# A change to a kernel

A Trainium2 kernel in raw Bass. Each change is traced through the code before it is run; then its result is given, and at the end why.

## The inputs

From the reference program:

~~~python
D_MODEL = 2048
BATCH = 1
SEQ = 256
DEPTH = 2
DEC_BATCH = 8
DEC_SEQ = 8
PAST_LEN = 256
PAGE_SIZE = 128
N_EVEN = (DEPTH + 1) // 2
N_ODD = DEPTH // 2
W_LRU = D_MODEL // 2
H_LRU = 16
BLK_LRU = W_LRU // H_LRU
CONV_LRU = 4
LRU_C = 8.0
H_ATT = 8
DV = (D_MODEL // 2) // H_ATT
DH = DV // 2
W_ATT = H_ATT * DV
W_IN_EVEN = 3 * W_ATT + 2 * W_LRU
W_OUT_EVEN = W_ATT + W_LRU
W_SC = D_MODEL
SC_CONV = 3
D_FF = 4 * D_MODEL
ROPE_THETA = 10000.0
RMS_EPS = 1e-6
Q_BLOCK = 128
NEG_INF = -1e30
kernel_name = "hybrid_rglru_diffattn_shortconv_decode_step"
~~~

The reference program's inputs, by name, type and shape:

~~~text
x_prompt: float32 [1, 256, 2048]
x_sample: float32 [8, 8, 2048]
cache_k: float32 [1, 20, 128, 8, 128]
cache_v: float32 [1, 20, 128, 8, 128]
state_lru_h: float32 [1, 8, 1024]
state_lru_conv: float32 [1, 8, 3, 1024]
state_sconv: float32 [1, 8, 2, 2048]
page_table: int32 [8, 2]
c_prompt: float32 [1, 2048]
c_sample: float32 [8, 2048]
norm_mix: float32 [2, 2048]
norm_mlp: float32 [2, 2048]
ada_mix_w: float32 [2, 2048, 6144]
ada_mix_b: float32 [2, 6144]
ada_mlp_w: float32 [2, 2048, 6144]
ada_mlp_b: float32 [2, 6144]
mlp_w1: float32 [2, 2048, 8192]
mlp_w2: float32 [2, 8192, 2048]
w_in_even: float32 [1, 2048, 5120]
w_out_even: float32 [1, 2048, 2048]
lru_conv_w: float32 [1, 4, 1024]
lru_conv_b: float32 [1, 1024]
lru_wa: float32 [1, 16, 64, 64]
lru_ba: float32 [1, 16, 64]
lru_wx: float32 [1, 16, 64, 64]
lru_bx: float32 [1, 16, 64]
lru_lam: float32 [1, 1024]
q_norm: float32 [1, 64]
k_norm: float32 [1, 64]
lambda_q1: float32 [1, 64]
lambda_k1: float32 [1, 64]
lambda_q2: float32 [1, 64]
lambda_k2: float32 [1, 64]
subln: float32 [1, 128]
w_in_odd: float32 [1, 2048, 6144]
sconv_w: float32 [1, 3, 2048]
w_out_odd: float32 [1, 2048, 2048]
~~~

## The kernel

This version passes the check below. Parts that the changes do not touch are left out, as marked.

~~~python
from contextlib import ExitStack, contextmanager
import numpy as np
import concourse.bass as bass
from concourse import mybir
F32 = mybir.dt.float32
F32R = mybir.dt.float32r
I32 = mybir.dt.int32
ALU = mybir.AluOpType
ACT = mybir.ActivationFunctionType
AX_X = mybir.AxisListType.X
P = 128
D = 2048
KT = D // P
SEQ, NB, DS = 256, 8, 8
TS = NB * DS
T = SEQ + TS
NC = 1 + NB
# ... lines 18 to 94 left out
        self.base, self.off = 0, 0
# ... lines 96 to 102 left out
def looped(eng, lo, hi, per):
    if hi - lo == 1:
        yield lo
        return
    before = [(t, t.base, t.off) for t in per]
    with eng.Fori(lo, hi) as i:
        for t, base, off in before:
            t.base, t.off = base + i * per[t], off - lo * per[t]
        yield i
    for t, base, off in before:
        added = t.off - (off - lo * per[t])
        assert added == per[t], f"a turn adds {added}, not {per[t]}"
        t.base, t.off = base, off + (hi - lo) * per[t]
def trunk_kernel(nc, A, O):
    with ExitStack() as ctx:
# ... lines 118 to 126 left out
        def new(name, shape, dt=F32):
            return at(name, region(4 * int(np.prod(shape[1:]))), shape, dt)
        def sem(name):
            return ctx.enter_context(nc.semaphore(name))
        TILE = 4 * T
        xT = new("xT", [P, KT, T])
        RH = region(2 * KT * TILE)
        h_hi = at("h_hi", RH, [P, KT, T], F32R)
        h_lo = at("h_lo", RH + KT * TILE, [P, KT, T], F32R)
        RU = region(2 * KT * TILE)
        u_hi = at("u_hi", RU, [P, KT, T], F32R)
        u_lo = at("u_lo", RU + KT * TILE, [P, KT, T], F32R)
# ... lines 139 to 147 left out
        mod = new("mod", [P, 4, 48, NC])
        rstd = new("rstd", [P, T])
        amp = new("amp", [P, KT, NC])
# ... lines 151 to 173 left out
        RM = region(14848)
        tmp4 = at("tmp4", RM + 4608, [P, 2, 4, T])
        mtmp = at("mtmp", RM + 4608, [P, 2, 2, T])
        sq_sum = at("sq_sum", RM + 9728, [P, 2, T])
        sq_new = at("sq_new", RM + 12288, [P, 2, T])
        x_sq_a = at("x_sq_a", RU + 24 * TILE, [P, 4, 2, T])
        x_sq_b = at("x_sq_b", RM + 4608, [P, 4, 2, T])
# ... lines 181 to 218 left out
        aux = ctx.enter_context(nc.psum_tensor("aux", [P, 2, 512], F32))
# ... lines 220 to 224 left out
        def C(name, rows=P):
            return const[0:rows, COL[name][0]:COL[name][1]]
# ... lines 227 to 255 left out
        x_even, x_odd, x_squared = sems("x_even x_odd x_squared")
# ... lines 257 to 259 left out
        ada_copied, fold_done, mod_ready = sems("ada_copied fold_done mod_ready")
        x_ready = sems("x_ready")
        sq_ready, sq_summed, norm_log, norm_root, h_scaled, h_prompt, h_val, h_hi_ready, h_ready = sems(
            "sq_ready sq_summed norm_log norm_root h_scaled h_prompt h_val h_hi_ready h_ready")
        u_val, u_hi_ready, u_ready = sems("u_val u_hi_ready u_ready")
# ... lines 265 to 281 left out
        stored = sems("stored")
# ... lines 283 to 288 left out
            return W[256 * k:256 * (k + 1), bass.ds(col, GCOLS)].rearrange("(k p) n -> p k n", p=P)
        def ada_burst(W, k, col):
            return W[P * k:P * (k + 4), bass.ds(col, GCOLS)].rearrange("(k p) n -> p k n", p=P)
        ADA = [A["ada_mix_w"][0], A["ada_mlp_w"][0], A["ada_mix_w"][1], A["ada_mlp_w"][1]]
# ... lines 293 to 299 stand in the diff
        @block.sync
        def _(sp):
            K, KW, KN = Tally(), Tally(), Tally()
            def load(src):
                slot = K.off % SLOTS
# ... lines 305 to 317 left out
            def ada_wide(a, g):
                for k in range(8):
                    slot = KW.off % WIDE
# ... lines 321 to 324 left out
            def ada_narrow(a, g, tiles):
                if not (isinstance(KN.now, int) and KN.now == 0):
                    sp.wait_ge(narrow_used, KN.now)
                sp.dma_start(narrow[:, :, :], ada_burst(ADA[a], tiles[0], g * GCOLS)).then_inc(narrow_in, 16)
# ... lines 329 to 413 left out
        def _(pool):
            stores = [0]
            def store(dst, src):
                pool.dma_start(dst, src).then_inc(stored, 16)
# ... lines 418 to 432 left out
            for b in range(NB):
                if b == 1:
                    pool.wait_ge(stored, 64)
# ... lines 436 to 467 left out
            pool.wait_ge(stored, 16 * stores[0])
        @block.scalar
        def _(act):
            K, G, U, AG, AF, AW, AN = Tally(), Tally(), Tally(), Tally(), Tally(), Tally(), Tally()
            N = [0]
            fn = nc.scalar.activation
            def split(n=4):
                for _ in range(n):
                    slot = K.off % SLOTS
                    act.wait_ge(landed[slot], (K.now - slot) * 4 + 16)
                    if not (isinstance(K.now, int) and K.now < SLOTS):
                        act.wait_ge(chunk_used, K.now - 3)
                    fn(w_hi[:, slot], raw[:, slot], ACT.Copy).then_inc(hi_ready, 1)
                    K.up()
            def multiplied(ahead=4):
                act.wait_ge(chunk_used, K.now - ahead)
            def ada_out(wide=False, opening=False):
# ... lines 485 to 492 left out
                fn(ares[:, :], acc, ACT.Copy).then_inc(ada_copied, 1)
# ... lines 494 to 506 left out
            fn(c_th[:, :, :], aux[:, 0, 0:KT * NC].rearrange("p (c k) -> p c k", k=KT), ACT.Tanh, scale=0.5).then_inc(c_tanh, 1)
# ... lines 508 to 539 left out
            def x_pair(k):
                j = 2 * k + 1
                act.wait_ge(setup_t, SETUP_X + j + 1)
                fn(xT[:, j, :], mm[:, (j % 4) // 2, j % 2, 0:T], ACT.Copy).then_inc(x_odd, 1)
                act.wait_ge(x_even, k + 1)
                act.wait_ge(x_odd, k + 1)
                out = x_sq_a[:, k] if k < 4 else x_sq_b[:, k - 4]
                fn(out, xT[:, 2 * k:2 * k + 2, :], ACT.Square).then_inc(x_squared, 1)
# ... lines 548 to 557 left out
                act.wait_ge(sp_val, 2)
                fn(sp8[:, 4], sp8[:, 3], ACT.Ln).then_inc(sp_fn, 1)
            def root():
                act.wait_ge(sq_summed, N[0] + 1)
# ... lines 562 to 589 stand in the diff
                    split()
            def turns_with_ada(n):
                with looped(act, 0, n, {K: 8, AG: 1, AN: 4}):
                    split(6)
                    ada_out()
                    split(2)
            def mlp(last, groups=0):
                def hidden(r, j, ahead=4):
                    multiplied(ahead)
                    fn(mtmp[:, r], mm[:, r, :, 0:T], ACT.Relu).then_inc(relu_out, 1)
                    act.wait_ge(u_val, U.now + 1)
                    fn(u_hi[:, bass.ds(j, 2), :], mtmp[:, r], ACT.Copy).then_inc(u_hi_ready, 1)
                    U.up()
                def block_(ahead):
                    if groups:
                        with looped(act, 0, 4, {K: 8, U: 2, AG: 1, AN: 4}) as i:
                            split()
                            hidden(0, i * 4)
                            split(2)
                            ada_out()
                            split(2)
                            hidden(1, i * 4 + 2)
                        split(6)
                        ada_out()
                        split(2)
                        rounds(5 + ahead)
                    else:
                        with looped(act, 0, 4, {K: 8, U: 2}) as i:
                            split()
                            hidden(0, i * 4)
                            split()
                            hidden(1, i * 4 + 2)
                        rounds(7 + ahead)
                with looped(act, 0, BLOCKS - last, {K: 64, U: 8, AG: groups, AN: 4 * groups}):
                    block_(1)
                if last:
                    block_(0)
# ... lines 627 to 675 left out
            for i in range(17):
# ... lines 677 to 688 left out
                if i != 8:
# ... lines 690 to 693 left out
                    fn(tok[0:TS, 2, cols], tok_bank(n)[0:TS, 2 * P:3 * P], ACT.Copy).then_inc(tok_ready, 1)
                if i % 4 == 3:
                    ada_out(True)
            for h in range(H + 1):
# ... lines 698 to 705 left out
                if h >= 1:
# ... lines 707 to 709 left out
                    fn(p_t[:, (h - 1) % 2], mm[:, 2, (h - 1) % 2, 0:384], ACT.Copy).then_inc(p_pt, 1)
                    act.wait_ge(p_o, h)
                    fn(pj[:, h - 1, 0:SEQ], p_sum((h - 1) % 2), ACT.Copy).then_inc(p_out, 1)
                    if h % 2 == 0:
                        ada_out(True)
            def s_keys(b):
# ... lines 716 to 718 left out
                fn(s_kT[:, 0:4, :], mm[:, 0, :, :].rearrange("p a (h k) -> p (a h) k", h=2), ACT.Copy).then_inc(s_kTe, 1)
# ... lines 720 to 733 left out
            fn(small[:, 1, 12:16], small[:, 1, 8:12], ACT.Ln, scale=1.0 / DV, bias=C("eps")).then_inc(s_log, 1)
            act.wait_ge(s_log, 1)
            fn(small[:, 1, 12:16], small[:, 1, 12:16], ACT.Exp, scale=-0.5).then_inc(s_root, 1)
            def mixed(n):
                first = 4 * n if n < 2 else 16 + 4 * n
                fn(h_hi[:, 4 * n:4 * n + 4, :], pj[:, first:first + 4, :], ACT.Copy).then_inc(y_hi, 1)
# ... lines 740 to 743 left out
            def rooted(i):
# ... lines 745 to 747 left out
                fn(l_g[:, 1, i % 2, 0:SEQ], (mm[:, 2, 1], aux[:, 0])[i % 2][:, 0:SEQ], ACT.Ln, scale=1.0 / DV,
                   bias=C("eps")).then_inc(o_log, 1)
                act.wait_ge(o_log, i + 1)
                fn(l_g[:, 1, i % 2, 0:SEQ], l_g[:, 1, i % 2, 0:SEQ], ACT.Exp, scale=-0.5).then_inc(o_root, 1)
            act.wait_ge(stored, 64)
# ... lines 753 to 778 left out
            fn(lrow[:, 512:1024], aux[0:36, 0, :], ACT.Copy).then_inc(l_row, 1)
# ... lines 780 to 786 left out
            with looped(act, 0, KT // 2, {K: 12, G: 3}) as j:
                split()
                multiplied()
                fn(mtmp[:, 0], mm[:, 0, :, 0:T], ACT.Copy).then_inc(c_copied, 1)
                split(8)
                G.up(3)
                act.wait_ge(pair_free, G.now + 2)
                fn(u_hi[:, bass.ds(j * 2, 2), :], mtmp[:, 1], ACT.Copy).then_inc(u_hi_ready, 1)
            split()
            act.wait_ge(st_rowT, 1)
            act.wait_ge(stored, 128)
# ... lines 798 to 805 left out
            for n in range(1, 12, 2):
# ... lines 807 to 809 left out
                fn(ytok[0:rows, tt, 512 * k:512 * k + 512], mm[0:rows, (n % 6) // 2, n % 2, :], ACT.Copy).then_inc(y_odd, 1)
        @block.vector
        def _(dve):
            K, G, U, steps = Tally(), Tally(), Tally(), Tally()
            G.off = 2
            N = [0]
            v = nc.vector
            def step(ins):
                ins.then_inc(vec_steps, 1)
                steps.up()
            def settle():
                dve.wait_ge(vec_steps, steps.now)
            def split(n=4):
                for _ in range(n):
                    slot = K.off % SLOTS
                    dve.wait_ge(hi_ready, K.now + 1)
                    v.tensor_tensor(w_lo[:, slot], raw[:, slot], w_hi[:, slot].bitcast(F32), ALU.subtract
                                    ).then_inc(lo_ready, 1)
                    K.up()
            def multiplied(ahead=4):
                dve.wait_ge(chunk_used, K.now - ahead)
# ... lines 831 to 834 left out
            v.scalar_tensor_tensor(cs[:, :, 0:NC].rearrange("p k c -> p c k"), c_th[:, :, :], 1.0,
                                   aux[:, 0, 0:KT * NC].rearrange("p (c k) -> p c k", k=KT), ALU.add, ALU.mult
                                   ).then_inc(cs_ready, 1)
            def x_sum(k):
# ... lines 839 to 856 stand in the diff
                settle()
                v.tensor_reduce(lams[:, 0:2], lamw[:, :].rearrange("p (a d) -> p a d", a=2), AX_X, ALU.add
                                ).then_inc(lam_sum, 1)
                step(v.tensor_scalar(hb[:, 0], vec[:, ROW["lru_ba"]:ROW["lru_ba"] + LT], 0.5, None, ALU.mult))
# ... lines 861 to 863 left out
                settle()
                v.tensor_tensor(sp8[:, 1], sp8[:, 0], L, ALU.min).then_inc(sp_val, 1)
            AG, X, R, SQ = Tally(), Tally(), Tally(), Tally()
            X.off = 1
            def ada_bias(a, g):
                AG.up()
                dve.wait_ge(fold_done, AG.now)
                bias = vec[:, bass.ds(g * 4 + ADA_B[a], 4)].unsqueeze(2).broadcast_to([P, 4, NC])
                v.tensor_tensor(mod[:, a, bass.ds(g * 4, 4), :], folded.rearrange("p (t c) -> p t c", c=NC), bias,
# ... lines 873 to 931 stand in the diff
            v.memset(gated_s[:, :, :], 0.0).then_inc(x_ready, 1)
            SQ.up(8)
            dve.wait_ge(in_rows, 16 * IN_ROWS)
            dve.wait_ge(setup_t, 18)
# ... lines 936 to 940 left out
            v.tensor_copy(xl_s[:, :, :, 0:3], hist[:, :, 0:24].rearrange("p t (b k) -> p t b k", k=3))
            v.tensor_copy(h0[:, :, :], hist[:, :, 24:32]).then_inc(setup_e, 1)
            dve.wait_ge(setup_t, 20)
            v.tensor_copy(sc_hist[:, :, :, :], mm[:, 1, 0, 0:256].rearrange("p (t b k) -> p t b k", b=NB, k=2)).then_inc(setup_e, 1)
# ... lines 945 to 951 stand in the diff
            split(3)
            parameters()
            def lam_difference():
                dve.wait_ge(lam_exp, 1)
                step(v.tensor_tensor(lams[:, 4:5], lams[:, 3:4], lams[:, 2:3], ALU.subtract))
                settle()
                v.tensor_scalar(lams[:, 5:6], lams[:, 4:5], -LAM_INIT, None, ALU.add).then_inc(lam_val, 1)
                dve.wait_ge(sp_fn, 1)
                v.tensor_scalar(sp8[:, 3], sp8[:, 2], 1.0, None, ALU.add).then_inc(sp_val, 1)
            def lam_columns():
                dve.wait_ge(lam_mm, 1)
                step(v.tensor_copy(lam[:, 0:1], mm[:, 2, 0, 0:1]))
                settle()
                step(v.scalar_tensor_tensor(lam[:, 1:2], C("second"), lam[:, 0:1], C("first"), ALU.mult, ALU.add))
            def softplus():
                dve.wait_ge(sp_val, 2)
                step(v.tensor_scalar(sp8[:, 5], sp8[:, 3], -1.0, None, ALU.add))
                settle()
                step(v.tensor_scalar(sp8[:, 6], sp8[:, 5], 0.0, None, ALU.is_equal))
                settle()
                step(v.tensor_tensor(sp8[:, 7], sp8[:, 5], sp8[:, 6], ALU.add))
                settle()
                step(v.reciprocal(sp8[:, 8], sp8[:, 7]))
                dve.wait_ge(sp_fn, 2)
                settle()
                step(v.tensor_tensor(sp8[:, 9], sp8[:, 4], sp8[:, 8], ALU.mult))
                settle()
# ... lines 979 to 983 left out
                settle()
                step(v.tensor_scalar(hb[:, 2], sp8[:, 9], 2.0, None, ALU.mult))
                step(v.tensor_scalar(hb[:, 3], sp8[:, 9], -4.0, None, ALU.mult))
            def gathered(p, c):
# ... lines 988 to 990 left out
                def put(out, part):
                    if p == 0:
                        return v.tensor_copy(out, part)
                    return v.tensor_tensor(out, out, part, ALU.add)
                bank, j = mm[:, c % 2], 2 * (c % 4)
                if c < 4:
                    put(xl_p[:, j:j + 2, 3:3 + SEQ], bank[:, :, 0:SEQ])
                    ins = put(xl_s[:, j:j + 2, :, 3:3 + DS], bank[:, :, SEQ:T].rearrange("p t (b q) -> p t b q", b=NB))
# ... lines 999 to 1001 left out
                G.up()
            for p in range(4):
                for c in range(8):
# ... lines 1005 to 1007 left out
                        if p < 3:
                            norm_block(p + 1)
                    split(1)
# ... lines 1011 to 1017 stand in the diff
                        if c == 6:
                            lam_columns()
                            softplus()
            N[0] = 1
            def residual(r, j, n, ahead=4, squares=False):
                multiplied(ahead)
                dve.wait_ge(x_ready, X.now)
                gate = mod[:, n, bass.ds(j + 2 * KT, 2), 1:NC]
                step(v.tensor_tensor(gated_s[:, :, :].rearrange("p t (b q) -> p t b q", b=NB),
                                     mm[:, r, :, SEQ:T].rearrange("p t (b q) -> p t b q", b=NB),
                                     gate.unsqueeze(3).broadcast_to([P, 2, NB, DS]), ALU.mult))
                for m in range(2):
                    x = xT[:, bass.ds(j + m, 1), 0:SEQ].rearrange("p o t -> p (o t)")
                    g = mod[:, n, bass.ds(j + m + 2 * KT, 1), 0:1].rearrange("p o c -> p (o c)")
                    ins = v.scalar_tensor_tensor(x, mm[:, r, m, 0:SEQ], g, x, ALU.mult, ALU.add)
                ins.then_inc(pair_free, 1)
                settle()
                x = xT[:, bass.ds(j, 2), SEQ:T]
                v.tensor_tensor(x, x, gated_s[:, :, :], ALU.add).then_inc(x_ready, 1)
# ... lines 1037 to 1043 stand in the diff
                    step(v.memset(sq_sum[:, :, :], 0.0))
                    settle()
                    per |= {SQ: 2, steps: 4}
# ... lines 1047 to 1057 stand in the diff
                    if n < len(extra):
                        extra[n]()
                out0()
                if mid is not None:
# ... lines 1062 to 1068 left out
            def mlp(n, last, groups=0):
                def hidden(r, j):
                    R.up()
                    dve.wait_ge(relu_out, R.now)
                    v.tensor_tensor(mtmp[:, r], mtmp[:, r], mtmp[:, r], ALU.mult).then_inc(u_val, 1)
                    U.up()
                    dve.wait_ge(u_hi_ready, U.now)
                    v.tensor_tensor(u_lo[:, bass.ds(j, 2), :], mtmp[:, r], u_hi[:, bass.ds(j, 2), :].bitcast(F32),
                                    ALU.subtract).then_inc(u_ready, 1)
                def block_(ahead, group=None, squares=False, second=None):
                    if group is not None:
                        a, g0 = group
                        with looped(dve, 0, 4, {K: 8, R: 2, U: 2, AG: 1}) as i:
                            turn_with_ada(lambda: hidden(0, i * 4), lambda: hidden(1, i * 4 + 2), a, g0 + i)
                    else:
                        with looped(dve, 0, 4, {K: 8, R: 2, U: 2}) as i:
                            split()
                            hidden(0, i * 4)
                            split()
                            hidden(1, i * 4 + 2)
                    if ahead:
                        outward(n, squares, second)
                    else:
                        with looped(dve, 0, 3, {K: 8, G: 2, X: 2, steps: 2}) as i:
                            split()
                            residual(0, i * 4, n)
                            split()
                            residual(1, i * 4 + 2, n)
                        split()
                        residual(0, 12, n)
                        residual(1, 14, n, ahead=0)
                per = {G: 8, R: 8, U: 8, X: 8, steps: 8}
                if groups:
                    block_(1, (2, 8), second=(2, 4))
                    with looped(dve, 1, BLOCKS - 1, {K: 64, AG: 5, **per}) as b:
                        block_(1, (3, b * 4 - 4), second=(2, b + 4))
                    block_(1, (3, 8), squares=True, second=(2, 7))
                else:
                    with looped(dve, 0, BLOCKS - last, {K: 64, **per}):
                        block_(1)
                    if last:
                        block_(0)
# ... lines 1111 to 1151 left out
            def recurrence(i):
# ... lines 1153 to 1176 left out
                v.tensor_copy(lstage[:, 2 * i:2 * i + 2, 28:36], l_m[:, :, SEQ + DS - 1:T:DS]).then_inc(l_stage, 1)
            dve.wait_ge(pair_free, G.now)
# ... lines 1179 to 1189 left out
            dve.wait_ge(pair_free, G.now)
# ... lines 1191 to 1195 left out
            def qk_turned(i):
# ... lines 1197 to 1201 left out
                v.tensor_tensor(pj[:, qk_tile(i), :], a_t1[:, i % 2], a_t2[:, i % 2], ALU.add).then_inc(qk_ready, 1)
# ... lines 1203 to 1246 left out
            dve.wait_ge(stored, 64)
# ... lines 1248 to 1290 left out
            v.tensor_tensor(s_kT[:, 2:4, :].rearrange("p a (n d) -> p (a n) d", n=2),
                            aux[:, 0, :].rearrange("p (n d) -> p n d", n=4),
                            small[:, 1, 12:16].unsqueeze(2).broadcast_to([P, 4, P]), ALU.mult).then_inc(s_norm, 1)
            def low(n, turn):
                first = 4 * n if n < 2 else 16 + 4 * n
                dve.wait_ge(y_hi, turn)
                v.tensor_tensor(h_lo[:, 4 * n:4 * n + 4, :], pj[:, first:first + 4, :],
                                h_hi[:, 4 * n:4 * n + 4, :].bitcast(F32), ALU.subtract).then_inc(h_ready, 1)
# ... lines 1299 to 1308 left out
            for n in range(4):
                rows, cols = slice(4 * (n % 2), 4 * (n % 2) + 4), slice(SEQ + 32 * (n // 2), SEQ + 32 * (n // 2) + 32)
# ... lines 1311 to 1320 left out
            low(1, 4)
            split(2)
            step(v.memset(sq_sum[:, :, :], 0.0))
            settle()
# ... lines 1325 to 1335 stand in the diff
            norm()
            Z = Tally()
            with looped(dve, 0, KT // 2, {K: 12, G: 3, U: 1, steps: 5, Z: 1}) as j:
                split(8)
# ... lines 1340 to 1344 left out
                G.up(2)
                v.tensor_tensor(c_s[:, :, :, 2:2 + DS], mm[:, 1, :, SEQ:T].rearrange("p t (b q) -> p t b q", b=NB),
                                mtmp[:, 0, :, SEQ:T].rearrange("p t (b q) -> p t b q", b=NB), ALU.mult).then_inc(pair_free, 2)
                dve.wait_ge(pair_free, G.now)
                v.tensor_copy(stage[:, bass.ds(j * 2, 2), 0:2], c_p[:, :, SEQ:SEQ + 2])
                v.tensor_copy(stage[:, bass.ds(j * 2, 2), 2:18].rearrange("p t (b k) -> p t b k", k=2),
                              c_s[:, :, :, DS:DS + 2])
                dve.wait_ge(u_ready, U.now)
                for k in range(3):
                    if k:
                        settle()
                    for m in range(2):
# ... lines 1357 to 1359 left out
                        if k == 0:
                            v.tensor_scalar(out_p, c_p[:, m, 0:SEQ], w, None, ALU.mult)
                            ins = v.tensor_scalar(out_s, c_s[:, m, :, 0:DS], w, None, ALU.mult)
# ... lines 1363 to 1369 left out
                G.up()
# ... lines 1371 to 1373 left out
                v.tensor_tensor(u_lo[:, bass.ds(j * 2, 2), :], mtmp[:, 1], u_hi[:, bass.ds(j * 2, 2), :].bitcast(F32),
                                ALU.subtract).then_inc(u_ready, 1)
            outward(2)
            norm()
            mlp(3, 1)
# ... lines 1379 to 1384 left out
        def _(pe):
            K, G, R, F, KF, KW, KN = Tally(), Tally(), Tally(), Tally(), Tally(), Tally(), Tally()
            N = [0]
            def mul(out, lhsT, rhs, first, last):
                return nc.tensor.matmul(out, lhsT, rhs, start=first, stop=last)
            def pair(r, hi, lo, inputs=None, free=None, count=G, before=None, between=None):
                pe.wait_ge(*(free or (pair_free, G.now + 1)))
                for s in range(SLOTS):
                    slot = K.off % SLOTS
# ... lines 1394 to 1403 stand in the diff
                            mul(out, w_hi[:, slot, kk, cols], lo[:, k, :], False, False)
                            ins = mul(out, w_lo[:, slot, kk, cols], hi[:, k, :], False, k == KT - 1)
                    ins.then_inc(chunk_used, 1)
                    K.up()
                    if between is not None:
                        between(s)
                count.up()
            def pairs(n, hi, lo, inputs=None):
                if inputs is not None:
                    pair(0, hi, lo, inputs)
                    pair(1, hi, lo)
                    n -= 2
                if n:
                    with looped(pe, 0, n // 2, {K: 8, G: 2}):
                        pair(0, hi, lo)
                        pair(1, hi, lo)
            def ada_tile_in(k, w):
                strip = slice(32 * (k % 4), 32 * (k % 4) + 32)
                return mul(acc[strip, :], cs[:, k, :], w, k < 4, k >= KT - 4)
            def ada_first(count):
                for n in range(KF.now, KF.now + count):
# ... lines 1425 to 1440 left out
            def ada_narrow(tiles):
                if tiles[0] == 0 and not (isinstance(F.now, int) and F.now == 0):
                    pe.wait_ge(ada_copied, F.now)
                pe.wait_ge(narrow_in, KN.now * 16 + 16)
                for k in tiles:
# ... lines 1446 to 1448 left out
            def fold():
                if not (isinstance(F.now, int) and F.now == 0):
                    pe.wait_ge(mod_ready, F.now)
                F.up()
                pe.wait_ge(ada_copied, F.now)
                for t in range(4):
                    ins = mul(folded[:, NC * t:NC * t + NC], ares[:, P * t:P * t + P], C("fold"), True, True)
                ins.then_inc(fold_done, 1)
            def turn_with_ada(hi, lo, inputs=None, free=(None, None), count=G, after=None):
                def burst(first):
                    return lambda s: ada_narrow(range(first + 2 * s, first + 2 * s + 4)) if s % 2 == 0 else None
                pair(0, hi, lo, inputs, free[0], count, before=burst(0))
# ... lines 1461 to 1471 stand in the diff
                        k = 4 * s + kk
                        mul(out, w_hi[:, slot, kk, cols], h_hi[:, k, :], k == KT // 2, False)
                        mul(out, w_hi[:, slot, kk, cols], h_lo[:, k, :], False, False)
                        ins = mul(out, w_lo[:, slot, kk, cols], h_hi[:, k, :], False, k == KT // 2 - 1)
# ... lines 1476 to 1484 stand in the diff
                return nc.tensor.transpose(out, in_, const[0:rows, 0:rows])
            pe.wait_ge(in_id, 16)
            pe.wait_ge(in_c, 32)
            turn(aux[:, 0, 0:KT], c_row_p[:, :], KT)
            turn(aux[:, 0, KT:KT * NC], c_row_s[:, :]).then_inc(setup_t, 1)
# ... lines 1490 to 1522 left out
            ada_first(4)
            fold()
            def quarter(p, c):
# ... lines 1526 to 1535 stand in the diff
                        mul(out, w_hi[:, slot, kk, cols], h_lo[:, k, :], False, False)
                        ins = mul(out, w_lo[:, slot, kk, cols], h_hi[:, k, :], False, kk == 3)
                ins.then_inc(chunk_used, 1)
                K.up()
                G.up()
            for p in range(4):
                for c in range(8):
# ... lines 1543 to 1546 left out
                    if p == 0 and c == 4:
                        pe.wait_ge(lam_val, 1)
                        mul(mm[:, 2, 0, 0:1], C("ones", 1), lams[:, 5:6], True, True).then_inc(lam_mm, 1)
            def gates(j):
# ... lines 1551 to 1553 left out
                for n in range(2):
                    out = (aux[:, 0], mm[:, 2, 0])[n]
                    mul(out[:, 0:SEQ], wgate[:, n, j, :], xl_p[:, j, 3:3 + SEQ], True, True)
                    ins = mul(out[:, SEQ:T].rearrange("p (b q) -> p b q", b=NB), wgate[:, n, j, :],
                              xl_s[:, j, :, 3:3 + DS], True, True)
# ... lines 1559 to 1571 left out
            for i in range(17):
                if i < 16:
# ... lines 1574 to 1576 left out
                    mul(mm[:, 1, i % 2, 0:T], C("halves"), a_sq[:, i % 2], True, True).then_inc(qk_ms, 1)
# ... lines 1578 to 1590 left out
                if i >= 1:
                    pe.wait_ge(qk_norm, i)
                    mul(mm[:, 0, (i - 1) % 2, 0:T], C("rot"), a_qn[:, (i - 1) % 2], True, True).then_inc(qk_rot, 1)
# ... lines 1594 to 1605 left out
            def p_values(h):
# ... lines 1607 to 1611 left out
                if r:
                    pe.wait_ge(mod_ready, F.now)
# ... lines 1614 to 1624 left out
                mul(out[:, P:SEQ], vtok[:, 1, cols], p_t[:, r, 2 * P:384], False, True).then_inc(p_o, 1)
# ... lines 1626 to 1690 left out
            pe.wait_ge(mod_ready, F.now)
# ... lines 1692 to 1703 left out
            pe.wait_ge(pair_free, G.now + 2)
# ... lines 1705 to 1712 left out
            for r in range(2):
                half_pair(r, 0)
                half_pair(r, 1)
                G.up()
            pe.wait_ge(l_stage, 1)
            for j in range(LT):
                bank = (mm[0:36, 2, 0, :], aux[0:36, 0, :])[j // 4]
                ins = turn(bank[:, P * (j % 4):P * (j % 4) + P], lstage[:, j, :])
            ins.then_inc(l_rowT, 1)
            pairs(6, h_hi, h_lo)
            def mlp(count, u0, groups=0):
                with looped(pe, 0, BLOCKS, {K: 64, G: 8, R: 8, UB: 8, F: groups, KN: 4 * groups}):
                    if groups:
                        turn_with_ada(h_hi, h_lo, h_inputs(count), ((pair_free, G.now + 1), lambda: (pair_free, G.now + 2)), R)
                        with looped(pe, 1, 4, {K: 8, R: 2, F: 1, KN: 4}):
                            turn_with_ada(h_hi, h_lo, None, ((relu_out, R.now - 1), lambda: (relu_out, R.now - 1)), R)
                    else:
                        pair(0, h_hi, h_lo, h_inputs(count), (pair_free, G.now + 1), R)
                        pair(1, h_hi, h_lo, None, (pair_free, G.now + 2), R)
                        with looped(pe, 1, 4, {K: 8, R: 2}):
                            for r in range(2):
# ... lines 1734 to 1740 stand in the diff
                    else:
                        pair(0, u_hi, u_lo, u_inputs, (relu_out, R.now - 1))
                        pair(1, u_hi, u_lo, None, (relu_out, R.now))
                    with looped(pe, 1, 4, {K: 8, G: 2}):
                        for r in range(2):
                            pair(r, u_hi, u_lo)
# ... lines 1747 to 1761 stand in the diff
            ins.then_inc(st_rowT, 1)
            pair(1, u_hi, u_lo)
            with looped(pe, 1, 4, {K: 8, G: 2}):
                pair(0, u_hi, u_lo)
# ... lines 1766 to 1772 stand in the diff
                rows = P if tt < 2 else TS
                if n >= 6:
                    pe.wait_ge((y_even, y_odd)[n % 2], (n - 6) // 2 + 1)
                for m in range(4):
                    ins = turn(mm[0:rows, (n % 6) // 2, n % 2, P * m:P * m + P], xT[:, 4 * k + m, P * tt:P * tt + rows])
# ... lines 1778 to 1786 left out
OUTS = [("y_p", (SEQ, D), (1, SEQ, D)), ("y_s", (TS, D), (NB, DS, D)),
        ("k_p", (SEQ, WL), (1, 1, SEQ, H, 2 * DH)), ("v_p", (SEQ, WL), (1, 1, SEQ, H, DV)),
        ("k_s", (TS, WL), (1, NB, DS, H, 2 * DH)), ("v_s", (TS, WL), (1, NB, DS, H, DV)),
# ... lines 1790 to 1792 left out
def kernel(**inputs):
# ... lines 1794 to 1796 left out
    arrays = {name: np.ascontiguousarray(inputs[name]) for name in INS}
# ... lines 1798 to 1804 left out
~~~

## The check

Each version is built for the chip and then run in the instruction-level simulator with its race detector on. The run must end, and the outputs must be finite and agree with the reference within bounds. A version can fail by a data race, a semaphore race, a deadlock, NaN or inf, wrong values, a read of memory that it has not written, or a refusal by the build. The simulator fills memory that was never written with NaN and refuses most reads of bytes that still belong to an earlier tile.

## Change 1, to the kernel above

~~~diff
--- before.py
+++ after.py
@@ -293,7 +293,8 @@
         ADA_B = [ROW["ada_mix_b"], ROW["ada_mlp_b"], ROW["ada_mix_b"] + 48, ROW["ada_mlp_b"] + 48]
         GAIN = [ROW["norm_mix"], ROW["norm_mlp"], ROW["norm_mix"] + KT, ROW["norm_mlp"] + KT]
         MOD_READY = [8, 24, 48, 48]
-        H_READY = [0, 8, 12, 16]
+        H_READY = [0, 10, 16, 22]
+        UNITS = [(0, 1), (1, 1), (2, 2), (4, 4), (8, 4), (12, 4)]
         X_READY = [1, 9, 41, 49, 81]
         OPENING = [0, 4, 1, 5, 2, 6, 3, 7, 8, 9]
         BURSTS = [2, 2, 1, 1, 1, 1, 0, 0]
@@ -562,28 +563,32 @@
                 fn(rstd[:, :], aux[:, 0, 0:T], ACT.Ln, scale=1.0 / D, bias=C("eps")).then_inc(norm_log, 1)
                 act.wait_ge(norm_log, N[0] + 1)
                 fn(rstd[:, :], rstd[:, :], ACT.Exp, scale=-0.5).then_inc(norm_root, 1)
-            def prompt(n, b):
-                act.wait_ge(h_scaled, 4 * n + b + 1)
-                for k in range(4 * b, 4 * b + 4):
-                    out = tmp4[:, b % 2, k % 4, 0:SEQ]
+            def prompt(n, u):
+                first, count = UNITS[u]
+                act.wait_ge(h_scaled, 6 * n + u + 1)
+                for k in range(first, first + count):
+                    out = tmp4[:, k // 4 % 2, k % 4, 0:SEQ]
                     ins = fn(out, out, ACT.Identity, scale=amp[:, k, 0:1], bias=mod[:, n, k, 0:1])
                 ins.then_inc(h_prompt, 1)
-            def high(n, b):
-                act.wait_ge(h_val, 4 * n + b + 1)
-                act.wait_ge(h_prompt, 4 * n + b + 1)
-                fn(h_hi[:, 4 * b:4 * b + 4, :], tmp4[:, b % 2], ACT.Copy).then_inc(h_hi_ready, 1)
+            def high(n, u):
+                first, count = UNITS[u]
+                act.wait_ge(h_val, 6 * n + u + 1)
+                act.wait_ge(h_prompt, 6 * n + u + 1)
+                fn(h_hi[:, first:first + count, :], tmp4[:, first // 4 % 2, first % 4:first % 4 + count], ACT.Copy
+                   ).then_inc(h_hi_ready, 1)
             def norm_block(b):
                 act.wait_ge(amp_ready, b + 1)
-                prompt(0, b)
-                high(0, b)
+                for u in range(3) if b == 0 else (b + 2,):
+                    prompt(0, u)
+                    high(0, u)
             def norm():
                 n = N[0]
                 act.wait_ge(amp_ready, n + 4)
                 prompt(n, 0)
-                for b in range(4):
-                    high(n, b)
-                    if b < 3:
-                        prompt(n, b + 1)
+                for u in range(6):
+                    high(n, u)
+                    if u < 5:
+                        prompt(n, u + 1)
                 N[0] += 1
             def rounds(n):
                 with looped(act, 0, n, {K: 4}):
@@ -839,18 +844,16 @@
                 dve.wait_ge(x_squared, k + 1)
                 settle()
                 new = x_sq_a[:, k] if k < 4 else x_sq_b[:, k - 4]
-                if k < 7:
-                    out = x_sq_a[:, 0] if k < 6 else sq_sum[:, :, :]
-                    step(v.tensor_tensor(out, x_sq_a[:, 0], new, ALU.add))
+                if k < 6:
+                    step(v.tensor_tensor(x_sq_a[:, 0], x_sq_a[:, 0], new, ALU.add))
                 else:
-                    v.tensor_tensor(sq_sum[:, :, :], sq_sum[:, :, :], new, ALU.add).then_inc(sq_ready, 8)
+                    v.tensor_tensor(sq_sum[:, :, :], x_sq_a[:, 0], new, ALU.add).then_inc(sq_ready, 8)
             for k in range(8):
                 dve.wait_ge(setup_t, SETUP_X + 2 * k + 1)
                 v.tensor_copy(xT[:, 2 * k, :], mm[:, k % 2, 0, 0:T]).then_inc(x_even, 1)
                 if k >= 3:
                     x_sum(k - 2)
             x_sum(6)
-            x_sum(7)
             def parameters():
                 L = vec[:, ROW["lru_lam"]:ROW["lru_lam"] + LT]
                 step(v.tensor_tensor(lamw[:, :], lam4[:, 0:2 * DH], lam4[:, 2 * DH:4 * DH], ALU.mult))
@@ -873,59 +876,73 @@
                                 ALU.add).then_inc(mod_ready, 1)
             def inverse_root():
                 dve.wait_ge(norm_root, N[0] + 1)
-            def scaled(b):
-                if b >= 2:
-                    dve.wait_ge(h_ready, H_READY[N[0]] + b - 1)
-                v.tensor_tensor(tmp4[:, b % 2], xT[:, 4 * b:4 * b + 4, :],
-                                rstd[:, :].unsqueeze(1).broadcast_to([P, 4, T]), ALU.mult).then_inc(h_scaled, 1)
+            def scaled(u):
+                first, count = UNITS[u]
+                if first >= 8:
+                    dve.wait_ge(h_ready, H_READY[N[0]] + u - 1)
+                v.tensor_tensor(tmp4[:, first // 4 % 2, first % 4:first % 4 + count], xT[:, first:first + count, :],
+                                rstd[:, :].unsqueeze(1).broadcast_to([P, count, T]), ALU.mult).then_inc(h_scaled, 1)
             def amplitude(tiles=slice(0, KT)):
                 n, count = N[0], tiles.stop - tiles.start
-                if n == 3:
-                    dve.wait_ge(stored, 160)
                 gain = vec[:, GAIN[n] + tiles.start:GAIN[n] + tiles.stop].unsqueeze(2).broadcast_to([P, count, NC])
                 v.scalar_tensor_tensor(amp[:, tiles, :], mod[:, n, KT + tiles.start:KT + tiles.stop, :], 1.0, gain,
                                        ALU.add, ALU.mult).then_inc(amp_ready, 1)
-            def value(n, b):
-                out, tiles = tmp4[:, b % 2], slice(4 * b, 4 * b + 4)
-                dve.wait_ge(h_scaled, 4 * n + b + 1)
+            def value(n, u):
+                first, count = UNITS[u]
+                out, tiles = tmp4[:, first // 4 % 2, first % 4:first % 4 + count], slice(first, first + count)
+                dve.wait_ge(h_scaled, 6 * n + u + 1)
                 sample = out[:, :, SEQ:T].rearrange("p t (b q) -> p t b q", b=NB)
-                step(v.tensor_tensor(sample, sample, amp[:, tiles, 1:NC].unsqueeze(3).broadcast_to([P, 4, NB, DS]),
+                step(v.tensor_tensor(sample, sample, amp[:, tiles, 1:NC].unsqueeze(3).broadcast_to([P, count, NB, DS]),
                                      ALU.mult))
                 settle()
-                v.tensor_tensor(sample, sample, mod[:, n, tiles, 1:NC].unsqueeze(3).broadcast_to([P, 4, NB, DS]),
+                v.tensor_tensor(sample, sample, mod[:, n, tiles, 1:NC].unsqueeze(3).broadcast_to([P, count, NB, DS]),
                                 ALU.add).then_inc(h_val, 1)
-            def low_half(n, b):
-                dve.wait_ge(h_hi_ready, 4 * n + b + 1)
-                v.tensor_tensor(h_lo[:, 4 * b:4 * b + 4, :], tmp4[:, b % 2], h_hi[:, 4 * b:4 * b + 4, :].bitcast(F32),
-                                ALU.subtract).then_inc(h_ready, 1)
+            def low_half(n, u):
+                first, count = UNITS[u]
+                dve.wait_ge(h_hi_ready, 6 * n + u + 1)
+                v.tensor_tensor(h_lo[:, first:first + count, :], tmp4[:, first // 4 % 2, first % 4:first % 4 + count],
+                                h_hi[:, first:first + count, :].bitcast(F32), ALU.subtract).then_inc(h_ready, 1)
             def norm_block(b):
                 dve.wait_ge(mod_ready, 2 * b + 2)
                 amplitude(slice(4 * b, 4 * b + 4))
                 dve.wait_ge(amp_ready, b + 1)
-                value(0, b)
-                low_half(0, b)
+                if b == 0:
+                    value(0, 0)
+                    value(0, 1)
+                    low_half(0, 0)
+                    value(0, 2)
+                    low_half(0, 1)
+                    low_half(0, 2)
+                else:
+                    value(0, b + 2)
+                    low_half(0, b + 2)
             def norm():
                 n = N[0]
-                dve.wait_ge(mod_ready, MOD_READY[n])
-                amplitude()
                 inverse_root()
+                if n == 3:
+                    dve.wait_ge(stored, 160)
                 scaled(0)
                 dve.wait_ge(amp_ready, n + 4)
                 value(n, 0)
-                for b in range(1, 4):
-                    scaled(b)
-                    value(n, b)
-                    low_half(n, b - 1)
-                low_half(n, 3)
+                for u in range(1, 6):
+                    scaled(u)
+                    value(n, u)
+                    low_half(n, u - 1)
+                    if u == 4:
+                        split(1)
+                low_half(n, 5)
                 N[0] += 1
-            def square(j):
+            def square(j, last=False):
                 dve.wait_ge(x_ready, X.now)
                 if not (isinstance(SQ.now, int) and SQ.now == 0):
                     dve.wait_ge(sq_ready, SQ.now)
                 x = xT[:, bass.ds(j, 2), :]
-                step(v.tensor_tensor(sq_new[:, :, :], x, x, ALU.mult))
-                settle()
-                v.tensor_tensor(sq_sum[:, :, :], sq_sum[:, :, :], sq_new[:, :, :], ALU.add).then_inc(sq_ready, 1)
+                if last:
+                    v.tensor_tensor(sq_new[:, :, :], x, x, ALU.mult).then_inc(sq_ready, 1)
+                else:
+                    step(v.tensor_tensor(sq_new[:, :, :], x, x, ALU.mult))
+                    settle()
+                    v.tensor_tensor(sq_sum[:, :, :], sq_sum[:, :, :], sq_new[:, :, :], ALU.add).then_inc(sq_ready, 1)
                 SQ.up()
             dve.wait_ge(x_odd, KT // 2)
             dve.wait_ge(x_even, KT // 2)
@@ -945,7 +962,8 @@
             dve.wait_ge(setup_e, 3)
             v.memset(small[:, :, :], 0.0).then_inc(pair_free, 2)
             inverse_root()
-            scaled(0)
+            for u in range(3):
+                scaled(u)
             split(1)
             ada_bias(0, OPENING[1])
             norm_block(0)
@@ -1011,7 +1029,7 @@
                     if c == 1:
                         ada_bias(0, OPENING[2 * p + 2])
                     if c == 2 and p < 3:
-                        scaled(p + 1)
+                        scaled(p + 3)
                     if p == 0:
                         if c == 3:
                             lam_difference()
@@ -1037,7 +1055,14 @@
                 G.up()
                 X.up()
                 if squares:
-                    square(j)
+                    square(j, squares == "last")
+            def last_pairs(n):
+                split()
+                residual(0, 12, n, squares=True)
+                split(3)
+                dve.wait_ge(mod_ready, MOD_READY[N[0]])
+                amplitude()
+                residual(1, 14, n, ahead=3, squares="last")
             def outward(n, squares=True, group=None):
                 per = {K: 8, G: 2, X: 2, steps: 2}
                 if squares:
@@ -1047,11 +1072,13 @@
                 if group is not None:
                     turn_with_ada(lambda: residual(0, 0, n, squares=squares), lambda: residual(1, 2, n, squares=squares),
                                   *group)
-                with looped(dve, 0 if group is None else 1, 4, per) as i:
+                with looped(dve, 0 if group is None else 1, 3 if squares else 4, per) as i:
                     split()
                     residual(0, i * 4, n, squares=squares)
                     split()
                     residual(1, i * 4 + 2, n, squares=squares)
+                if squares:
+                    last_pairs(n)
             def turn_with_ada(out0, out1, a, g, extra=(), mid=None):
                 for n in range(4):
                     split(1)
@@ -1325,11 +1352,12 @@
             residual(0, 0, 0, ahead=2, squares=True)
             split()
             residual(1, 2, 0, squares=True)
-            with looped(dve, 1, 4, {K: 8, G: 2, X: 2, SQ: 2, steps: 4}) as i:
+            with looped(dve, 1, 3, {K: 8, G: 2, X: 2, SQ: 2, steps: 4}) as i:
                 split()
                 residual(0, i * 4, 0, squares=True)
                 split()
                 residual(1, i * 4 + 2, 0, squares=True)
+            last_pairs(0)
             norm()
             mlp(1, 0, 5)
             step(v.memset(c_p[:, :, 0:2], 0.0))
@@ -1394,10 +1422,10 @@
                     if before is not None:
                         before(s)
                     pe.wait_ge(lo_ready, K.now + 1)
-                    if inputs is not None:
-                        inputs(s)
                     for kk in range(4):
                         k = 4 * s + kk
+                        if inputs is not None:
+                            inputs(s, kk)
                         for m in range(2):
                             out, cols = mm[:, r, m, 0:T], slice(P * m, P * m + P)
                             mul(out, w_hi[:, slot, kk, cols], hi[:, k, :], k == 0, False)
@@ -1461,11 +1489,16 @@
                 pair(1, hi, lo, None, free[1]() if free[1] else None, count, before=burst(8),
                      between=after or (lambda s: fold() if s == 2 else None))
             def h_inputs(count):
-                return lambda s: pe.wait_ge(h_ready, count + s + 1)
+                def wait(s, kk):
+                    if s == 0 and kk < 3:
+                        pe.wait_ge(h_ready, count + kk + 1)
+                    elif kk == 0:
+                        pe.wait_ge(h_ready, count + s + 3)
+                return wait
             def half_pair(r, s):
                 slot = K.off % SLOTS
                 pe.wait_ge(lo_ready, K.now + 1)
-                pe.wait_ge(h_ready, 4 + (s + 2) % 4 + 1)
+                pe.wait_ge(h_ready, 6 + (s + 2) % 4 + 1)
                 for kk in range(4):
                     for m in range(2):
                         out, cols = mm[:, r, m, 0:T], slice(P * m, P * m + P)
@@ -1476,9 +1509,15 @@
                 ins.then_inc(chunk_used, 1)
                 K.up()
             def norm():
-                pe.wait_ge(sq_ready, 8 * N[0] + 8)
+                pe.wait_ge(sq_ready, 8 * N[0] + (7 if N[0] else 8))
                 for k in range(2):
-                    ins = mul(aux[:, 0, 0:T], C("ones"), sq_sum[:, k, :], k == 0, k == 1)
+                    mul(aux[:, 0, 0:T], C("ones"), sq_sum[:, k, :], k == 0, False)
+                if N[0] == 0:
+                    pe.wait_ge(x_squared, 8)
+                else:
+                    pe.wait_ge(sq_ready, 8 * N[0] + 8)
+                for k in range(2):
+                    ins = mul(aux[:, 0, 0:T], C("ones"), sq_new[:, k, :], False, k == 1)
                 ins.then_inc(sq_summed, 1)
                 N[0] += 1
             def turn(out, in_, rows=P):
@@ -1526,10 +1565,12 @@
                 slot = K.now % SLOTS
                 pe.wait_ge(pair_free, G.now + 1)
                 pe.wait_ge(lo_ready, K.now + 1)
-                if c == 0:
-                    pe.wait_ge(h_ready, p + 1)
+                if c == 0 and p:
+                    pe.wait_ge(h_ready, p + 3)
                 for kk in range(4):
                     k = 4 * p + kk
+                    if c == p == 0 and kk < 3:
+                        pe.wait_ge(h_ready, kk + 1)
                     for m in range(2):
                         out, cols = mm[:, c % 2, m, 0:T], slice(P * m, P * m + P)
                         mul(out, w_hi[:, slot, kk, cols], h_hi[:, k, :], kk == 0, False)
@@ -1734,7 +1775,7 @@
                                 pair(r, h_hi, h_lo, None, (relu_out, R.now - 1), R)
                     base, off = UB.base, UB.off
                     UB.up(8)
-                    u_inputs = lambda s: pe.wait_ge(u_ready, base + (off + 2 * s + 2))
+                    u_inputs = lambda s, kk: pe.wait_ge(u_ready, base + (off + 2 * s + 2)) if kk == 0 else None
                     if groups:
                         relu = R.now
                         turn_with_ada(u_hi, u_lo, u_inputs, ((relu_out, relu - 1), lambda: (relu_out, relu)))
@@ -1747,15 +1788,15 @@
             UB = Tally()
             pe.wait_ge(l_row, 1)
             norm()
-            mlp(8, 0, 5)
+            mlp(10, 0, 5)
             norm()
             def three(inputs=None):
                 for r in range(3):
                     pair(r, h_hi, h_lo, inputs if r == 0 else None, (pair_free, G.now))
-            three(h_inputs(12))
+            three(h_inputs(16))
             with looped(pe, 1, KT // 2, {K: 12, G: 3}):
                 three()
-            pair(0, u_hi, u_lo, lambda s: pe.wait_ge(u_ready, 32 + 2 * s + 2))
+            pair(0, u_hi, u_lo, lambda s, kk: pe.wait_ge(u_ready, 32 + 2 * s + 2) if kk == 0 else None)
             for j in range(KT):
                 bank = aux[0:18, j // 4, :] if j < 8 else mm[0:18, 2, (j - 8) // 4, :]
                 ins = turn(bank[:, P * (j % 4):P * (j % 4) + P], stage[:, j, :])
@@ -1766,7 +1807,7 @@
                 pair(1, u_hi, u_lo)
             UB.off = 40
             norm()
-            mlp(16, 40)
+            mlp(22, 40)
             pe.wait_ge(x_ready, X_READY[4])
             for n in range(12):
                 tt, k = n // 4, n % 4
~~~

### Trace

1. Hunks in order.
   - Tables: `H_READY` becomes [0,10,16,22]; new `UNITS`.
   - Scalar: `prompt`, `high`, `norm_block`, `norm` go by six units over tmp4, h_hi, h_scaled, h_prompt, h_val, h_hi_ready.
   - Vector: `x_sum` stops at k=6; `scaled`, `value`, `low_half`, `norm_block`, `norm` go by units; the `stored` 160 wait moves; `split(1)` enters `norm`; `square` gains `last`.
   - Vector callers: three early `scaled`, then `scaled(p + 3)`; new `last_pairs`, used by `outward` and before norm 1, with loops ending at 3.
   - PE: `inputs(s, kk)`, `h_inputs`, `half_pair`, `norm` (aux bank 0, sq_sum, sq_new), `quarter`, and the counts 10, 16, 22.

2. Addresses in RM, with T=320. tmp4 is 4608..14848, so tmp4[0] is 4608..9728 and tmp4[1] is 9728..14848. sq_sum is 9728..12288 and sq_new is 12288..14848. x_sq_b[2] (k=6) is sq_sum's bytes, and x_sq_b[3] (k=7) is sq_new's bytes. Does norm 0 find the eighth square under the name sq_new? ACT writes it for k=7 and increments x_squared to 8, and PE has `pe.wait_ge(x_squared, 8)` before the sq_new matmuls. x_sum(1..6) covers pairs 0..6, with x_sum(6) adding x_sq_a[0] and x_sq_b[2] into sq_sum. Output and second input there are the same addresses element for element, and tensor_tensor has no two-port mode. All eight pairs are counted once.

3. The removed x_sum(7) took with it the DVE wait on x_squared 8. Does a later DVE write hit those bytes unordered? The first is scaled(3), into tmp4[1]. It follows `inverse_root()`, which waits norm_root, which follows sq_summed, which follows the PE reads. That chain orders both sq_new and sq_sum.

4. PE `norm`: aux gets matmuls with start on k=0 of sq_sum, then three with start False, the last with stop. The Trainium skill's PSUM page says a matmul without first_mm adds where the bit is set. Same bank, same columns, and no PE matmul between them, so the sum is right. The operands are SBUF fp32, as before.

5. Counts for norm 1: squares 0 and 2 give 2, loop i=1,2 gives 4, `last_pairs` gives 2, total 8, so sq_ready goes 8 to 16. PE waits 15, when sq_sum holds seven pairs, then 16 for sq_new. The last square waits `sq_ready, SQ.now`=15 before overwriting sq_new, which the seventh addition read. It never touches sq_sum, so PE's early read of sq_sum is unopposed. Norms 2 and 3 wait 23/24 and 31/32. In `outward` the first turn or i=0 gives 2, further turns bring 6, and `last_pairs` makes 8.

6. Loop tallies: with squares a turn adds K 8, G 2, X 2, SQ 2, steps 2*(1+1)=4, matching `per`. The last square has no `step`, but it sits outside a loop. Non-square `outward` still ends at 4.

7. `residual(1, 14, n, ahead=3, ...)` follows `split(3)`. Let L be the end of the last pair. After split() and residual(0,12), K=L. After three more splits K=L+3, and ahead=3 asks chunk_used ≥ L, exactly that pair. K returns to L+4 through the `split(1)` in `norm`.
   Can that split wait for ever? It needs hi_ready L+4. In the version before, DVE took all four splits before norm, so ACT makes that chunk without needing the norm. ACT's chunk L+3 waits chunk_used L, which PE reaches before its own norm.
   PE then needs lo_ready L+4 only at s=3 of the first pair, and DVE between needs nothing from PE. No cycle. w_lo slot 3 is free, since ACT's hi_ready for that chunk already followed chunk_used L.

8. `last_pairs` waits MOD_READY before amplitude. For norm 2, that is 48. mlp(1) adds 20 groups: 4 blocks of 4 plus one second each. The last second, (2,7), is in `outward`'s first turn, ahead of `last_pairs`. The 48th increment is therefore issued before the wait, with its fold fed by ACT and PE work of that turn. Norm 1 needs 24, and the code leaves 28 by then. The tiles read, mod[:,2,16:32], are groups (2,4..7), covered.

9. Is early writing of amp a WAR fault? Its readers are ACT `prompt` and DVE `value` of the previous norm. DVE's `low_half` waited h_hi_ready, and each `high` follows its h_prompt wait, so those reads are done. amp_ready reaches n+4 as before, since amplitude is called four times in norm 0 and once per norm after it.

10. The `stored` 160 wait for n=3 now stands after amp's write but before scaled(0). If the stored row aliased amp this would be a race. The printed `amp = new("amp", [P, KT, NC])` takes its own region, and every printed alias sits in RM, RU or RH. The row's declaration is left out. tmp4, h_hi and h_lo writes all still follow the wait.

11. Unit schedule. Norm n on DVE: scaled0, value0, scaled1, value1, low0, scaled2, value2, low1, scaled3, value3, low2, scaled4, value4, low3, split, scaled5, value5, low4, low5.
   scaled4 rewrites tmp4[0] and waits H_READY+3, i.e. units 0..2, which fill tmp4[0,0], [0,1], [0,2:4]. scaled5 waits +4, unit 3, all of tmp4[1]. ACT runs prompt0, high0, prompt1 and so on; each high(u) needs value(u), issued before low(u). No wait points backwards. In norm 0 the order value0, value1, low0, value2, low1, low2 meets ACT's order too, and scaled(3), (4), (5) at c=2 of p=0,1,2 precede blocks 1,2,3.

12. h_ready totals: 6 from norm 0, 4 from `low` give 10, then 16, then 22, matching H_READY and PE's 10, 16, 22. `h_inputs`: s=0 waits +1,+2,+3 for tiles 0, 1, 2-3; s=1 waits +4; s=2 +5; s=3 +6. Unit 3 is tiles 4..7, so +4 is right. `quarter` p=1 waits 4, p=3 waits 6. `half_pair` shifts 4 to 6 with the two more units. Each printed inputs lambda takes (s, kk).

13. PE's norm may begin one square earlier. Could aux bank 0 still be read? Norm 1 has `pe.wait_ge(l_row, 1)`. For norm 3 the row transposes' reader precedes ACT's later splits in the strict FIFO, and DVE's seventh square comes after taking those splits. `last_pairs` reads mm[:,0] and mm[:,1], not aux. That reader's lines are partly left out.

14. Weighing: no count, tally or range disagrees. The riskiest access is PE's read of sq_new, closed by `pe.wait_ge(x_squared, 8)` and the sq_ready 8n+8 wait. The remaining doubt is the moved `stored` wait against an undisplayed alias of amp. The forecast is a pass.

Verdict before the run: it passes the check (chance of passing: 87 in 100).

### Result

The version read memory that it had not written, or went out of bounds.

~~~text
RuntimeError: Attempt to read data for sbuf tensor sq_new_88 (id: 45) accessed memory that's potentially conflicting with
  - x_sq_b_90 (line 126, 
~~~

## Trying a fix

The message names a read through `sq_new` of bytes held by `x_sq_b`; line 126 belongs to `x_sq_b`. A row pair takes 2*320*4 = 2560 bytes, so `x_sq_b[:, 3]` starts at 4608 + 3*2560 = 12288, exactly where `sq_new` starts. In norm 0, ACT writes the eighth square as `x_sq_b[:, 3]`, and no `square` has yet written `sq_new`. The change removed `x_sum(7)`, which read it by its own name, and made PE read `sq_new` in every norm. Waiting on `x_squared` 8 orders the access but does not pass the bytes to another tensor. PE therefore has to read `x_sq_b[:, 3]` in norm 0 and `sq_new` afterwards. A DVE copy would only add work. `sq_sum` needs nothing: `x_sum(6)` writes it by that name.

~~~diff
--- before.py
+++ after.py
@@ -1515,8 +1515,10 @@
                 if N[0] == 0:
                     pe.wait_ge(x_squared, 8)
+                    new = x_sq_b[:, 3]
                 else:
                     pe.wait_ge(sq_ready, 8 * N[0] + 8)
+                    new = sq_new[:, :, :]
                 for k in range(2):
-                    ins = mul(aux[:, 0, 0:T], C("ones"), sq_new[:, k, :], False, k == 1)
+                    ins = mul(aux[:, 0, 0:T], C("ones"), new[:, k, :], False, k == 1)
                 ins.then_inc(sq_summed, 1)
                 N[0] += 1
~~~

Norm 0 now reads the eighth square through the tensor ACT wrote, and the later norms read `sq_new` after `square` wrote it. Both views are [P, 2, T] in F32; no count, semaphore or space changes. The later write of `tmp4[:, 1]` still follows PE's reads through `sq_summed` and `norm_root`. The remaining risk is a second fault in the unit schedule, the early aux write or the moved `stored` wait, all hidden until now. Chance of passing: 82 in 100.

The patched version passed the check.

The run confirms that reading the eighth square as `x_sq_b[:, 3]` in norm 0 satisfies the checker; the patched version was not run on a chip. The patch only quiets the check: PE reads the same 2560 bytes per partition in the same order, behind the same waits. It gives up no overlap and no part of the change. The unit schedule, the early aux write and the moved `stored` wait passed together, and no run tested them alone.

## Why change 1 failed

The deciding rule is the check's own: it refuses most reads of bytes that still belong to an earlier tile, this matmul's among them, whatever their address and whatever semaphore orders the read. Before the change `x_sum(7)` read the last pair as `x_sq_b[:, k - 4]` and left the result in `sq_sum`, the only name that PE then read.

A chip would likely be unharmed by the failing version (not run): both names cover the same 2560 bytes in the same order, and `pe.wait_ge(x_squared, 8)` orders the read after the write.

The trace in hindsight. Step 2 went wrong. It asked whether norm 0 finds the eighth square under the name `sq_new`, worked out that `x_sq_b[3]` lies on the same bytes, and then closed the question with `pe.wait_ge(x_squared, 8)`. It took equal addresses to make two names interchangeable. The question to ask was who writes under the name `sq_new`: in the printed lines only `square` does, and it first runs after norm 0.

Step 3 looked at what the removal of `x_sum(7)` did to later writes, but not at the names read.

Step 14 picked the right access as the riskiest and closed it with the same waits. Its remaining doubt, the moved `stored` wait, stands unchanged in the patched version, which passed the check with it.

To carry over. When a change moves a read from one overlapping tensor name to another, find the last write under the name being read, and check that no other tensor has written those bytes since. Matching bytes and a correct semaphore wait do not satisfy a checker that tracks ownership by tensor.
